# A change to a kernel

A Trainium2 kernel in Tile for eight cores. Each change is traced through the code before it is run; then its result is given, and at the end why.

## The inputs

From the reference program:

~~~python
D_MODEL = 2048
BATCH = 1
SEQ = 256
DEPTH = 1
GRID_W = 64
CTX_LEN = 256
EPS = 1e-6
ATT_HEADS = 16
ATT_KV_HEADS = 4
ATT_GROUP = ATT_HEADS // ATT_KV_HEADS
ATT_HEAD_DIM = 128
ATT_WIDTH = ATT_HEADS * ATT_HEAD_DIM
ATT_KV_WIDTH = ATT_KV_HEADS * ATT_HEAD_DIM
WINDOW = 128
Q_BLOCK = 128
ROPE_BASE = 10000.0
HG_HEADS = 16
HG_EXPAND = 128
HG_HEAD_V = 128
HG_FDIM = HG_HEADS * HG_EXPAND
HG_VDIM = HG_HEADS * HG_HEAD_V
CHUNK = 64
LB_REST_INIT = 1.5
N_BRANCH = 2
OFF_ATT_Q = 0
OFF_ATT_K = OFF_ATT_Q + ATT_WIDTH
OFF_ATT_V = OFF_ATT_K + ATT_KV_WIDTH
OFF_ATT_G = OFF_ATT_V + ATT_KV_WIDTH
OFF_HG_Q = OFF_ATT_G + ATT_WIDTH
OFF_HG_FF = OFF_HG_Q + HG_FDIM
OFF_HG_FB = OFF_HG_FF + HG_FDIM
OFF_HG_I = OFF_HG_FB + HG_FDIM
OFF_HG_G = OFF_HG_I + HG_VDIM
OFF_MERGE = OFF_HG_G + HG_VDIM
IN_COLS = OFF_MERGE + N_BRANCH * D_MODEL
kernel_name = 'hybrid_hgrn2_swa_sink_block'
_drawn_inputs = setup_float32
def setup_float32(seed: int = 0) -> dict:
    key = jax.random.key(0)
    ks = jax.random.split(key, 17)
    f32 = jnp.float32
    nrm = lambda k, shape: jax.random.normal(k, shape, dtype=f32)
    return {
        'x': nrm(ks[0], (BATCH, SEQ, D_MODEL)),
        'c': nrm(ks[1], (BATCH, D_MODEL)),
        'ctx': nrm(ks[2], (BATCH, CTX_LEN, D_MODEL)),
        'c_ctx': nrm(ks[3], (D_MODEL,)),
        'w_ada': nrm(ks[4], (DEPTH, D_MODEL, 3 * D_MODEL)) * (0.5 * D_MODEL ** -0.5),
        'b_ada': nrm(ks[5], (DEPTH, 3 * D_MODEL)) * 0.02,
        'norm_gain': 1.0 + 0.02 * nrm(ks[6], (DEPTH, D_MODEL)),
        'w_in': nrm(ks[7], (DEPTH, D_MODEL, IN_COLS)) * D_MODEL ** -0.5,
        'b_merge': nrm(ks[8], (DEPTH, N_BRANCH, D_MODEL)) * 0.02,
        'lb_logits_fwd': (0.1 * nrm(ks[9], (DEPTH + 1, HG_FDIM))).at[-1].add(LB_REST_INIT),
        'lb_logits_bwd': (0.1 * nrm(ks[10], (DEPTH + 1, HG_FDIM))).at[-1].add(LB_REST_INIT),
        'hgrn_norm_gain': 1.0 + 0.02 * nrm(ks[11], (DEPTH, HG_VDIM)),
        'w_o_hgrn': nrm(ks[12], (DEPTH, HG_VDIM, D_MODEL)) * HG_VDIM ** -0.5,
        'sink_logits': nrm(ks[13], (DEPTH, ATT_HEADS)) * 0.5,
        'w_o_attn': nrm(ks[14], (DEPTH, ATT_WIDTH, D_MODEL)) * ATT_WIDTH ** -0.5,
        'w_out': nrm(ks[15], (DEPTH, D_MODEL, D_MODEL)) * D_MODEL ** -0.5,
        'final_norm_gain': 1.0 + 0.02 * nrm(ks[16], (D_MODEL,)),
    }
def setup_float32(seed=0):
    import zlib
    import numpy as np
    out = dict(_drawn_inputs(seed))
    spreads = {}
    factors = {'ctx': 6.502,
     'c_ctx': 3.121,
     'b_ada': 5.965,
     'norm_gain': 8.0,
     'b_merge': 21.596,
     'lb_logits_fwd': 2.936,
     'lb_logits_bwd': 2.984,
     'hgrn_norm_gain': 39.943,
     'sink_logits': 8.0,
     'final_norm_gain': 8.418}
    for name, (base, spread) in spreads.items():
        noise = np.random.default_rng([zlib.crc32(name.encode()), seed]).standard_normal(out[name].shape)
        drawn = base * np.exp(spread * noise) if base else spread * noise
        out[name] = jnp.asarray(drawn.astype(out[name].dtype))
    for name, factor in factors.items():
        out[name] = (out[name] * factor).astype(out[name].dtype)
    return out
def setup_inputs():
    return {k: jnp.asarray(v).astype(jnp.bfloat16) for k, v in setup_float32(0).items()}
~~~

## The kernel

This version passes the check below.

~~~python
import contextlib
import numpy as np
import concourse.bass as bass
import concourse.tile as tile
from concourse import mybir
from concourse.replica_groups import get_cc_xor_peer_info
BF = mybir.dt.bfloat16
F32 = mybir.dt.float32
ALU = mybir.AluOpType
ACTF = mybir.ActivationFunctionType
N_CORES = 8
EIGHT = ("core_a", "core_b", "hbm")
OFF_Q, OFF_K, OFF_V, OFF_AG = 0, 2048, 2560, 3072
OFF_HQ, OFF_FF, OFF_FB, OFF_I, OFF_HG = 5120, 7168, 9216, 11264, 13312
OFF_MA, OFF_MB = 15360, 17408
EPS = 1e-6
SCALE = 128.0 ** -0.5
def input_shard_spec():
    return {
        "w_o_hgrn": (None, None, EIGHT),
        "w_o_attn": (None, None, EIGHT),
        "w_out": (None, None, EIGHT),
        "norm_gain": (None, EIGHT),
        "b_merge": (None, None, EIGHT),
        "lb_logits_fwd": (None, EIGHT),
        "lb_logits_bwd": (None, EIGHT),
        "hgrn_norm_gain": (None, EIGHT),
        "sink_logits": (None, EIGHT),
        "final_norm_gain": (EIGHT,),
        "ctx": (None, EIGHT, None),
    }
def _tables():
    import ml_dtypes
    bf = ml_dtypes.bfloat16
    t = np.arange(256)
    row, col = (t // 64).astype(np.float32), (t % 64).astype(np.float32)
    half = 64
    inv = (1.0 / (np.float32(10000.0) ** (np.arange(0, half, 2, dtype=np.float32) / np.float32(half)))).astype(np.float32)
    ar, ac = row[:, None] * inv[None, :], col[:, None] * inv[None, :]
    ang = np.concatenate([ar, ar, ac, ac], axis=-1).astype(np.float32)
    cos, sin = np.cos(ang).T.astype(np.float32), np.sin(ang).T.astype(np.float32)
    rope = np.concatenate([cos, sin], axis=1)
    flat = np.concatenate([np.ones_like(cos), np.zeros_like(sin)], axis=1)
    rope = np.ascontiguousarray(np.concatenate([rope, flat], axis=0))
    P = np.zeros((128, 128), np.float32)
    for i in range(32):
        P[i, 32 + i] = -1.0
        P[32 + i, i] = 1.0
        P[64 + i, 96 + i] = -1.0
        P[96 + i, 64 + i] = 1.0
    ident = np.eye(128, dtype=np.float32)
    s = np.arange(128)[:, None]
    tt = np.arange(128)[None, :]
    m0 = np.where(tt <= s, 0.0, -1e30)
    m1 = np.where(tt >= s, 0.0, -1e30)
    consts = np.concatenate([ident, P.T, m0, m1], axis=1).astype(bf)
    lm = np.zeros((128, 6, 32), np.float32)
    for p in range(128):
        a = p % 32
        for b in range(32):
            if a == b:
                lm[p, 0, b] = 1.0
            else:
                lvl = int(a ^ b).bit_length()
                lm[p, lvl, b] = 1.0
    masks = lm.reshape(128, 192).astype(bf)
    return rope, np.ascontiguousarray(consts), np.ascontiguousarray(masks)
def kernel(tc, ins, outs):
    nc = tc.nc
    rope_np, const_np, mask_np = _tables()
    rope_d = nc.inline_tensor(rope_np, name="rope_tab")
    const_d = nc.inline_tensor(const_np, name="const_tab")
    mask_d = nc.inline_tensor(mask_np, name="mask_tab")
    ctx_pools = []
    def pool(**kw):
        p = tc.tile_pool(**kw)
        ctx_pools.append(p)
        return p.__enter__()
    cst = pool(name="cst", bufs=1)
    wp = pool(name="wp", bufs=6)
    ps = pool(name="ps", bufs=1, space=bass.MemoryType.PSUM)
    def pp(shape, dt=F32, name="pp"):
        return ps.tile(shape, dt, tag="pp", name=name, bufs=3)
    def sm(shape, dt=F32, name="sm"):
        return ps.tile(shape, dt, tag="sm", name=name, bufs=4)
    def hg1(shape, dt=F32, name="hg1"):
        return ps.tile(shape, dt, tag="hg", name=name, bufs=1)
    def T(shape, dt, name, tag=None, bufs=None):
        return cst.tile(shape, dt, name=name, tag=tag or name, bufs=bufs)
    mod_all = T([128, 8, 8], F32, "mod_all")
    xgt = T([128, 2, 8, 256], BF, "xgt")
    xg = [xgt[:, e] for e in range(2)]
    cg = T([128, 8, 512], BF, "cg")
    kvo = T([128, 4096], BF, "kvo")
    kv_all = kvo[:, 0:4096].rearrange("p (r f) -> p r f", r=8)
    hb_all = T([128, 8, 512], BF, "hb_all")
    parts = (((0, 160), (160, 256)),) * 2
    ss_all = [T([128, 9, len(parts[t])], F32, "ss_all%d" % t) for t in range(2)]
    cg_flat = cg[:].rearrange("p r f -> p (r f)")
    xg_flat = xgt[:].rearrange("p e r f -> p (e r f)")
    ab_all = [cg_flat[:, t * 2048:(t + 1) * 2048].rearrange("p (r f) -> p r f", r=8) for t in range(2)]
    y_all = [[xg_flat[:, (t * 2 + j) * 1024:(t * 2 + j + 1) * 1024].rearrange("p (r f) -> p r f", r=8) for j in range(2)] for t in range(2)]
    o_all = [kvo[:, t * 2048:(t + 1) * 2048].rearrange("p (r f) -> p r f", r=8) for t in range(2)]
    w_in = ins["w_in"][0]
    w_ada = ins["w_ada"][0]
    b_ada = ins["b_ada"]
    def rows_of(ap):
        return ap.rearrange("(r c) -> r c", c=128)
    xo = T([64, 2048], BF, "xo")
    rows = T([38, 128], BF, "rows")
    rows2 = T([12, 128], BF, "rows2")
    consts = T([128, 512], BF, "consts")
    ident = consts[:, 0:128]
    rotT = consts[:, 128:256]
    pid = nc.sync.partition_id()
    nc.scalar.dma_start(out=xo[32:64, :], in_=ins["ctx"][0])
    nc.scalar.dma_start(out=consts[:], in_=const_d[:])
    nc.scalar.dma_start(out=rows[0:16, :], in_=rows_of(ins["c"][0, :]))
    nc.gpsimd.dma_start(out=rows[16:32, :], in_=rows_of(ins["c_ctx"][:]))
    nc.gpsimd.dma_start(out=rows[32:34, :], in_=rows_of(ins["norm_gain"][0, :]))
    nc.sync.dma_start(out=xo[0:32, :], in_=ins["x"][0, bass.ds(pid * 32, 32), :])
    nc.scalar.preload_act_table(ACTF.Tanh)
    pid_v = nc.vector.partition_id()
    half_v = (pid_v // 2) * 2
    def after(inst, on, why):
        tc.add_manual_dep(inst.ins, on.ins.name, mybir.DependencyInfo(mybir.DependencyClass.Sync, mybir.DependencyReason.DATA), reason=why)
    def wload(name, src, off, n=256, parts=1, on=None):
        w = wp.tile([128, 16, 256], BF, tag="w", name=name)
        v = src if off is None else src[:, bass.ds(off, n)]
        v = v.rearrange("(k p) c -> p k c", p=128)
        step = 16 // parts
        for i in range(parts):
            d = nc.sync.dma_start(out=w[:, i * step:(i + 1) * step, 0:n], in_=v[:, i * step:(i + 1) * step, :])
            g = on[i] if isinstance(on, list) else on
            if g is not None:
                after(d, g, "leave the queue free for the exchange")
        return w
    def hq_part(lo, hi):
        return nc.sync.dma_start(out=w_hq[:, lo:hi, :], in_=hq_src[:, lo:hi, :])
    w_sc = wload("w_sc", w_ada, pid * 256 + 2048)
    nc.sync.dma_start(out=rows[34:38, :], in_=b_ada[0, 0:4096].rearrange("(a b) -> a b", a=2)[:, bass.ds(pid * 256, 256)].rearrange("a (r c) -> a r c", c=128))
    w_sh = wp.tile([128, 16, 256], BF, tag="w", name="w_sh")
    sh_src = w_ada[:, bass.ds(pid * 256, 256)].rearrange("(k p) c -> p k c", p=128)
    for lo, hi in ((0, 12), (12, 16)):
        nc.sync.dma_start(out=w_sh[:, lo:hi, :], in_=sh_src[:, lo:hi, :])
    nc.sync.dma_start(out=rows2[0:4, :], in_=ins["lb_logits_fwd"][:].rearrange("l (r c) -> (l r) c", c=128))
    nc.sync.dma_start(out=rows2[4:8, :], in_=ins["lb_logits_bwd"][:].rearrange("l (r c) -> (l r) c", c=128))
    nc.sync.dma_start(out=rows2[8:12, :], in_=ins["b_merge"][0].rearrange("l (r c) -> (l r) c", c=128))
    w_hq = wp.tile([128, 16, 256], BF, tag="w", name="w_hq")
    hq_src = w_in[:, bass.ds(pid * 256 + OFF_HQ, 256)].rearrange("(k p) c -> p k c", p=128)
    hq_part(0, 3)
    warm_in = T([128, 512], BF, "warm_in")
    nc.vector.memset(warm_in[:], 0.0)
    mhalf = T([128, 8], F32, "mhalf")
    nc.gpsimd.memset(mhalf[:], -0.5)
    ones128 = T([128, 128], BF, "ones128")
    nc.vector.memset(ones128[:], 1.0)
    for t in range(2):
        nc.gpsimd.memset(ss_all[t][:], 1.0)
        nc.gpsimd.memset(ss_all[t][:, 8, :], EPS / len(parts[t]))
    zer = T([128, 256], F32, "zer")
    nc.gpsimd.memset(zer[:], 0.0)
    vmark = T([1, 2], F32, "vmark")
    nc.vector.tensor_copy(vmark[:, 0:1], zer[0:1, bass.ds(half_v, 1)])
    nc.vector.tensor_copy(vmark[:, 1:2], zer[0:1, bass.ds(half_v + 1, 1)])
    coll = tc.collective(
        replica_groups=[list(range(8))],
        shared_outs=[t[:] for t in (mod_all, xgt, cg, kvo, hb_all, *ss_all)],
        sems=15,
    )
    cc = coll.__enter__()
    def gather(i, dst, src):
        cc.remote_dma_broadcast_einops(dst, src, remote_sem=cc.sems[i], repeat="R p f -> S p R f")
        cc.wait_inc(cc.sems[i], 16, acquire=[dst])
    wps = hg1([128, 512], F32, "wps")
    def warm(n, on):
        for _ in range(n):
            w_ = nc.tensor.matmul(wps[:], warm_in[:, 0:128], warm_in[:], start=True, stop=True)
            if on is not None:
                after(w_, on, "keep the clock up until the exchange ends")
    warm(20, None)
    ss = T([64, 1], F32, "ss")
    rstd = T([64, 1], F32, "rstd")
    junk = T([128, 2048], BF, "junk")
    xoT = T([128, 2, 16, 32], BF, "xoT")
    nc.scalar.activation(junk[0:64, :], xo[:], ACTF.Square, accum_out=ss[:])
    nc.gpsimd.tensor_scalar(rstd[:], ss[:], 1.0 / 2048.0, EPS, ALU.mult, ALU.add)
    nc.gpsimd.tensor_tensor(rstd[:], rstd[:], mhalf[0:64, 0:1], ALU.pow)
    xs_op = nc.vector.tensor_scalar(xo[:], xo[:], rstd[:], None, ALU.mult)
    thc = T([32, 128], F32, "thc")
    nc.scalar.activation(thc[:], rows[0:32, :], ACTF.Tanh, scale=0.5)
    srow = T([32, 128], BF, "srow")
    nc.vector.scalar_tensor_tensor(srow[:], thc[:], 1.0, rows[0:32, :], ALU.add, ALU.mult)
    tps = sm([128, 64], BF, "tps")
    nc.tensor.transpose(tps[:, 0:32], srow[:], ident[0:32, 0:32])
    tp2 = sm([128, 64], BF, "tp2")
    tp2_mm = nc.tensor.transpose(tp2[:, 0:38], rows[:], ident[0:38, 0:38])
    cs = T([128, 2, 16], BF, "cs")
    with tc.issue_after(xs_op.ins):
        nc.vector.tensor_scalar(cs[:], tps[:, 0:32].rearrange("p (a b) -> p a b", a=2), 0.5, None, ALU.mult)
    tpx = sm([128, 16, 64], BF, "tpx")
    for k in range(16):
        tpx_mm = nc.tensor.transpose(tpx[:, k, :], xo[:, k * 128:(k + 1) * 128], ident[0:64, 0:64])
    tpv = tpx[:].rearrange("p k (h t) -> p h k t", h=2)
    x_out = nc.vector.tensor_copy(xoT[:, 0], tpv[:, 0])
    nc.scalar.copy(xoT[:, 1], tpv[:, 1])
    gather(1, xg[0], xoT[:, 0, 0:8].rearrange("p k t -> p (k t)"))
    own = T([128, 6], F32, "own")
    with tc.issue_after(x_out.ins):
        nc.vector.tensor_copy(own[:], tp2[:, 32:38])
    nc.vector.tensor_scalar(own[:, 4:6], own[:, 4:6], 1.0, None, ALU.add)
    mod_own = T([128, 8], F32, "mod_own")
    modp = pp([128, 2, 2], F32, "modp")
    for j in range(2):
        for k in range(16):
          with tc.issue_after(tpx_mm.ins):
            sc_mm = nc.tensor.matmul(modp[:, j, :], w_sc[:, k, j * 128:(j + 1) * 128], cs[:, :, k], start=(k == 0), stop=(k == 15))
    mods = [pp([128, 2], F32, "mods%d" % j) for j in range(2)]
    for lo, hi in ((0, 12), (12, 16)):
        for j in range(2):
            for k in range(lo, hi):
                m_mm = nc.tensor.matmul(mods[j][:], w_sh[:, k, j * 128:(j + 1) * 128], cs[:, :, k], start=(k == 0), stop=(k == 15))
    mod_v = mod_own[:].rearrange("p (j e) -> p j e", j=2)
    for j in range(2):
        a_op = nc.vector.tensor_scalar(mod_v[:, j, 0:2], modp[:, j, :], own[:, 4 + j:5 + j], own[:, j:j + 1], ALU.add, ALU.mult)
    for j in range(2):
        with tc.issue_after(a_op.ins):
            m_out = nc.vector.tensor_scalar(mod_v[:, j, 2:4], mods[j][:], own[:, 2 + j:3 + j], None, ALU.add)
    gather(0, mod_all[:], mod_own[:])
    warm(6, m_mm)
    w_ff = wp.tile([128, 16, 256], BF, tag="w", name="w_ff")
    ff_src = w_in[:, bass.ds(pid * 256 + OFF_FF, 256)].rearrange("(k p) c -> p k c", p=128)
    w_fb = wp.tile([128, 16, 256], BF, tag="w", name="w_fb")
    fb_src = w_in[:, bass.ds(pid * 256 + OFF_FB, 256)].rearrange("(k p) c -> p k c", p=128)
    for w_, src_, lo, hi in ((w_hq, hq_src, 3, 5), (w_hq, hq_src, 5, 8), (w_ff, ff_src, 0, 4), (w_ff, ff_src, 4, 8), (w_fb, fb_src, 0, 4), (w_fb, fb_src, 4, 8), (w_hq, hq_src, 8, 10), (w_hq, hq_src, 10, 12), (w_hq, hq_src, 12, 16), (w_ff, ff_src, 8, 11), (w_ff, ff_src, 11, 16), (w_fb, fb_src, 8, 16)):
        after(nc.sync.dma_start(out=w_[:, lo:hi, :], in_=src_[:, lo:hi, :]), m_mm, "leave the queue free for the exchange")
    w_ag = wload("w_ag", w_in, pid * 256 + OFF_AG, parts=2)
    half_ = pid // 2
    xT = T([128, 16, 512], BF, "xT")
    def modulate(half, src, lo=0, hi=16):
        ops = []
        for k in range(lo, hi):
            r, j = k // 2, k % 2
            a = mod_all[:, r, j * 4 + half: j * 4 + half + 1]
            b = mod_all[:, r, j * 4 + 2 + half: j * 4 + 3 + half]
            dst = xT[:, k, half * 256:(half + 1) * 256].rearrange("p (r t) -> p r t", r=8)
            v = src[k // 8][:, :, (k % 8) * 32:(k % 8 + 1) * 32]
            if k % 4 != 3:
                ops.append(nc.vector.tensor_scalar(dst, v, a, b, ALU.mult, ALU.add))
            else:
                ops.append(nc.scalar.activation(dst, v, ACTF.Identity, bias=b, scale=a))
        return ops
    def gated(fn, on):
        begin = len(nc.cur_bb.bb.instructions)
        fn()
        for i_ in nc.cur_bb.bb.instructions[begin:]:
            tc.add_manual_dep(i_, on.ins.name, mybir.DependencyInfo(mybir.DependencyClass.Sync, mybir.DependencyReason.DATA), reason="behind the first loads")
    mod_op = modulate(0, xg, 0, 8)
    gated(lambda: cc.remote_dma_broadcast_einops(xg[1], xoT[:, 0, 8:16].rearrange("p k t -> p (k t)"), remote_sem=cc.sems[6], repeat="R p f -> S p R f"), mod_op[6])
    cc.wait_inc(cc.sems[6], 16, acquire=[xg[1]])
    mod_op += modulate(0, xg, 8, 16)
    def proj_cm(w, j, cols, lo, hi, out):
        return [
            nc.tensor.matmul(out, w[:, k, j * 128:j * 128 + cols], xT[:, k, lo:hi], start=(k == 0), stop=(k == 15))
            for k in range(16)
        ]
    def proj_tm(w, c0, n, i, out):
        for k in range(16):
            mm = nc.tensor.matmul(out, xT[:, k, i * 128:(i + 1) * 128], w[:, k, c0:c0 + n], start=(k == 0), stop=(k == 15))
        return mm
    qs = T([128, 2, 256], F32, "qs")
    hqp = [pp([128, 512], F32, "hqp%d" % h) for h in range(2)]
    cons = {}
    def constants():
        half_mm = hq_mm
        with tc.issue_after(mod_op[6].ins), tc.issue_after(mod_op[7].ins), tc.issue_after(half_mm.ins):
            tp3 = pp([128, 64], BF, "tp3")
            nc.tensor.transpose(tp3[:, 0:12], rows2[:], ident[0:12, 0:12])
            r2 = T([128, 12], F32, "r2")
            nc.vector.tensor_copy(r2[:], tp3[:, 0:12])
            dl = T([128, 2, 2], F32, "dl")
            r2v = r2[:, 0:8].rearrange("p (d l h) -> p d l h", d=2, l=2)
            nc.vector.tensor_tensor(dl[:], r2v[:, :, 0, :], r2v[:, :, 1, :], ALU.subtract)
            thl = T([128, 2, 2], F32, "thl")
            nc.scalar.activation(thl[:], dl[:], ACTF.Tanh, scale=0.5)
            c2 = T([128, 2, 2], F32, "c2")
            c1 = T([128, 2, 2], F32, "c1")
            nc.vector.tensor_scalar(c2[:], thl[:], -0.25, 0.25, ALU.mult, ALU.add)
            nc.vector.tensor_scalar(c1[:], c2[:], -1.0, 1.0, ALU.mult, ALU.add)
            nc2 = T([128, 2, 2], F32, "nc2")
            nc.vector.tensor_scalar(nc2[:], c2[:], -1.0, None, ALU.mult)
            bmh = T([128, 4], F32, "bmh")
            nc.vector.tensor_scalar(bmh[:], r2[:, 8:12], 0.5, None, ALU.mult)
        cons.update(c1=c1, c2=c2, nc2=nc2, bmh=bmh)
    fps = [[sm([128, 512], F32, "f%dp%d" % (d, h)) for h in range(2)] for d in range(2)]
    mm_ = hq_mm = None
    for lo in (0, 8):
        for ps_, w_ in ((hqp, w_hq), (fps[0], w_ff), (fps[1], w_fb)):
            with contextlib.ExitStack() as st:
                if mm_ is not None:
                    st.enter_context(tc.issue_after(mm_.ins))
                for k in range(lo, lo + 8):
                    for h in range(2):
                        mm_ = nc.tensor.matmul(ps_[h][:, 0:256], w_[:, k, h * 128:(h + 1) * 128], xT[:, k, 0:256], start=(k == 0), stop=(k == 15))
            if ps_ is hqp:
                hq_mm = mm_
            if ps_ is fps[0] and lo == 0:
                constants()
    fx0_mm = mm_
    c1, c2, nc2, bmh = (cons[n_] for n_ in ("c1", "c2", "nc2", "bmh"))
    begin = len(nc.cur_bb.bb.instructions)
    cc.remote_dma_broadcast_einops(cg[:], xoT[:, 1].rearrange("p k t -> p (k t)"), remote_sem=cc.sems[2], repeat="R p f -> S p R f")
    for i_ in nc.cur_bb.bb.instructions[begin:]:
        tc.add_manual_dep(i_, hq_mm.ins.name, mybir.DependencyInfo(mybir.DependencyClass.Sync, mybir.DependencyReason.DATA), reason="behind the first loads")
    cmark = T([1, 2], F32, "cmark")
    c_out = nc.gpsimd.tensor_copy(cmark[:], xT[0:1, 12, 0:2])
    after(c_out, hq_mm, "behind the exchange")
    w_kv = wload("w_kv", w_in, half_ * 128 + (pid % 2) * 512 + OFF_K, n=128, on=c_out)
    rkv = T([128, 512], F32, "rkv")
    after(nc.sync.dma_start(out=rkv[:], in_=rope_d[bass.ds((pid % 2) * 128, 128), :]), c_out, "behind the exchange")
    w_q = wload("w_q", w_in, pid * 256 + OFF_Q, on=c_out)
    rope = T([128, 512], F32, "rope")
    after(nc.sync.dma_start(out=rope[:], in_=rope_d[0:128, :]), c_out, "behind the exchange")
    masks = T([128, 192], BF, "masks")
    after(nc.sync.dma_start(out=masks[:], in_=mask_d[:]), c_out, "behind the exchange")
    w_i = wload("w_i", w_in, pid * 256 + OFF_I)
    hgain = T([128, 256], BF, "hgain")
    after(nc.sync.dma_start(out=hgain[:], in_=ins["hgrn_norm_gain"][0, :].partition_broadcast(128)), c_out, "behind the exchange")
    sink = T([128, 2], BF, "sink")
    after(nc.sync.dma_start(out=sink[:], in_=ins["sink_logits"][0, :].partition_broadcast(128)), c_out, "behind the exchange")
    w_hg = wload("w_hg", w_in, pid * 256 + OFF_HG)
    w_gt = wload("w_gt", w_ada, pid * 256 + 4096)
    bgr = T([128, 256], BF, "bgr")
    after(nc.sync.dma_start(out=bgr[:], in_=b_ada[0, bass.ds(pid * 256 + 4096, 256)].partition_broadcast(128)), c_out, "behind the exchange")
    for h in range(2):
        th = T([128, 256], F32, "thq%d" % h, "t1k", 6)
        nc.scalar.activation(th[:], hqp[h][:, 0:256], ACTF.Tanh, scale=0.5)
        nc.vector.scalar_tensor_tensor(qs[:, h, :], th[:], 1.0, hqp[h][:, 0:256], ALU.add, ALU.mult)
    Q0 = T([128, 2, 256], BF, "Q0")
    nc.scalar.copy(Q0[:], qs[:])
    FX = T([128, 2, 2, 256], F32, "FX")
    QC = T([128, 2, 2, 256], F32, "QC", "junk")
    KC = T([128, 2, 2, 256], F32, "KC")
    FC = T([128, 2, 2, 257], F32, "FC")
    nc.gpsimd.memset(FC[:, 0, :, 256:257], 1.0)
    nc.gpsimd.memset(FC[:, 1, :, 0:1], 1.0)
    def f_x_post(d, ps_):
        for h in range(2):
            th = T([128, 256], F32, "thf%d%d" % (d, h), "t1k", 6)
            nc.scalar.activation(th[:], ps_[h][:, 0:256], ACTF.Tanh, scale=0.5)
            c1s, c2s, n2s = c1[:, d, h:h + 1], c2[:, d, h:h + 1], nc2[:, d, h:h + 1]
            nc.vector.tensor_scalar(FX[:, d, h, :], th[:], c2s, c1s, ALU.mult, ALU.add)
            nc.gpsimd.tensor_scalar(KC[:, d, h, :], th[:], n2s, c2s, ALU.mult, ALU.add)
            nc.vector.tensor_tensor(QC[:, d, h, :], qs[:, h, :], FX[:, d, h, :], ALU.mult)
    c_mms = []
    def f_ctx(d, w):
        ps_ = [sm([128, 512], F32, "fpc%d" % h) for h in range(2)]
        c_mms.clear()
        for k in range(16):
            for h in range(2):
                last = nc.tensor.matmul(ps_[h][:, 0:256], w[:, k, h * 128:(h + 1) * 128], xT[:, k, 256:512], start=(k == 0), stop=(k == 15))
                c_mms.append(last)
        for h in range(2):
            th = T([128, 256], F32, "thc%d%d" % (d, h), "t1k", 6)
            nc.scalar.activation(th[:], ps_[h][:, 0:256], ACTF.Tanh, scale=0.5)
            fc = T([128, 256], F32, "fc%d%d" % (d, h), "t1k", 6)
            nc.vector.tensor_scalar(fc[:], th[:], c2[:, d, h:h + 1], c1[:, d, h:h + 1], ALU.mult, ALU.add)
            if d == 0:
                nc.vector.tensor_tensor_scan(FC[:, 0, h, 0:256][:, ::-1], fc[:, ::-1], zer[:], 1.0, ALU.mult, ALU.add)
            else:
                nc.vector.tensor_tensor_scan(FC[:, 1, h, 1:257], fc[:], zer[:], 1.0, ALU.mult, ALU.add)
        return last
    f_x_post(0, fps[0])
    f_x_post(1, fps[1])
    gates = T([128, 2048], F32, "gates")
    gh = gates[:, 0:512].rearrange("p (a b) -> p a b", a=2)
    ga = gates[:, 512:1024].rearrange("p (h t) -> p h t", h=2)
    sg = gates[:, 1024:2048].rearrange("p (a b c) -> p a b c", a=2, b=2)
    agp = [pp([128, 512], F32, "agp%d" % h) for h in range(2)]
    for h in range(2):
        with tc.issue_after(mm_.ins):
            mm_ = proj_cm(w_ag, h, 128, 0, 256, agp[h][:, 0:256])[-1]
    cc.wait_inc(cc.sems[2], 16, acquire=[cg[:]])
    mod1 = modulate(1, (cg[:, :, 0:256], cg[:, :, 256:512]))
    with tc.issue_after(mod1[14].ins), tc.issue_after(mod1[15].ins):
        for h in range(2):
            th = T([128, 256], F32, "tha%d" % h, "t1k", 6)
            nc.scalar.activation(th[:], agp[h][:, 0:256], ACTF.Tanh, scale=0.5)
            nc.vector.scalar_tensor_tensor(ga[:, h, :], th[:], 1.0, agp[h][:, 0:256], ALU.add, ALU.mult)
    with tc.issue_after(mm_.ins):
        fl_ = f_ctx(0, w_ff)
    kp = pp([128, 512], F32, "kp")
    with tc.issue_after(fl_.ins):
        fl_ = proj_cm(w_kv, 0, 128, 0, 512, kp[:])[-1]
    kraw = T([128, 256], BF, "kraw")
    kv_own = T([128, 512], BF, "kv_own")
    nc.scalar.copy(kraw[:], kp[:, 0:256])
    kfl = T([128, 256], F32, "kfl", "t1k", 6)
    nc.scalar.copy(kfl[:], kp[:, 0:256])
    nc.scalar.copy(kv_own[:, 256:512], kp[:, 256:512])
    qT = T([128, 2, 256], BF, "qT")
    q_raw, q_flt = [], []
    def rotated(out, raw, flt, tab, on, nm):
        with tc.issue_after(on.ins):
            rt = sm([128, 512], F32, nm + "rt")
            nc.tensor.matmul(rt[:, 0:256], rotT, raw, start=True, stop=True)
        t1 = T([128, 256], F32, nm + "t1", "t1k", 6)
        t2 = T([128, 256], F32, nm + "t2", "t1k", 6)
        nc.vector.tensor_tensor(t1[:], flt, tab[:, 0:256], ALU.mult)
        nc.vector.tensor_tensor(t2[:], rt[:, 0:256], tab[:, 256:512], ALU.mult)
        return nc.vector.tensor_tensor(out, t1[:], t2[:], ALU.add)
    with tc.issue_after(fl_.ins):
        fl_ = f_ctx(1, w_fb)
    with tc.high_priority(offset=400):
        rotated(kv_own[:, 0:256], kraw[:], kfl[:], rkv, c_mms[6], "k")
        gather(3, kv_all, kv_own[:])
        k_out = nc.gpsimd.tensor_copy(cmark[:], kv_own[0:1, 0:2])
    def project_q(h):
        qp = pp([128, 512], F32, "qp")
        mms = proj_cm(w_q, h, 128, 0, 256, qp[:, 0:256])
        q_raw.append(T([128, 256], BF, "qraw%d" % h))
        nc.scalar.copy(q_raw[h][:], qp[:, 0:256])
        q_flt.append(T([128, 256], F32, "qfl%d" % h, "t1k", 6))
        nc.scalar.copy(q_flt[h][:], qp[:, 0:256])
        return mms
    def rotate_q(h, on):
        return rotated(qT[:, h, :], q_raw[h][:], q_flt[h][:], rope, on, "q%d" % h)
    with tc.issue_after(fl_.ins):
        mms = project_q(0)
    w_ma = wload("w_ma", w_in, pid * 256 + OFF_MA, on=k_out)
    w_mb = wload("w_mb", w_in, pid * 256 + OFF_MB)
    fgain = T([128, 256], BF, "fgain")
    after(nc.sync.dma_start(out=fgain[:], in_=ins["final_norm_gain"][:].partition_broadcast(128)), c_out, "behind the exchange")
    w_oa = wload("w_oa", ins["w_o_attn"][0], None)
    w_oh = wload("w_oh", ins["w_o_hgrn"][0], None)
    w_ot = wload("w_ot", ins["w_out"][0], None)
    x_own = T([128, 2, 256], BF, "x_own")
    after(nc.sync.dma_start(out=x_own[:], in_=ins["x"][0, :, bass.ds(pid * 256, 256)].rearrange("(t p) c -> p t c", p=128)), c_out, "behind the exchange")
    kT = T([128, 512], BF, "kT")
    vT = T([128, 512], BF, "vT")
    nc.vector.tensor_copy(kT[:], kv_all[:, bass.ds(half_v, 1), :].rearrange("p r f -> p (r f)"))
    v_out = nc.vector.tensor_copy(vT[:], kv_all[:, bass.ds(half_v + 1, 1), :].rearrange("p r f -> p (r f)"))
    q_out = rotate_q(0, project_q(1)[3])
    hgs = T([128, 256], F32, "hgs")
    hs_ = nc.gpsimd.tensor_scalar(hgs[:], hgain[:], 0.5, 0.0, ALU.mult, ALU.add)
    after(hs_, q_out, "not ahead of its load")
    wc = T([128, 2, 2, 256], BF, "wc")
    nc.gpsimd.tensor_tensor(wc[:, 0], FC[:, 0, :, 1:257], FC[:, 0, :, 0:256], ALU.subtract)
    nc.gpsimd.tensor_tensor(wc[:, 1], FC[:, 1, :, 0:256], FC[:, 1, :, 1:257], ALU.subtract)
    MQ, MK = {}, {}
    KS = T([128, 2, 256], BF, "KS")
    nc.vector.tensor_tensor(KS[:], KC[:, 0], KC[:, 1], ALU.add)
    def view(ap, off, dims):
        return bass.AP(ap.tensor, ap.offset + off, [list(ap.ap[0])] + dims)
    def mixed(t, c, f0):
        return view(t[:], f0 * c, [[512 + (c if f0 == 0 else -c), 2], [2 * c, 256 // c], [1, c]])
    def landed(t, c, f0):
        return view(t[:], f0 * c, [[c if f0 == 0 else -c, 2], [2 * c, 256 // c], [1, c]])
    def totals(t, n, f0):
        return view(t, f0, [[4 * n + (1 if f0 == 0 else -1), 2], [2, 2 * n], [0, 128 // n]])
    Tc = FX[:]
    for lvl in range(9):
        with contextlib.ExitStack() as st:
            for m_ in mod1[14:] + ([k_out] if lvl > 3 else []):
                st.enter_context(tc.issue_after(m_.ins))
            c = 1 << lvl
            if lvl < 8:
                mq = T([128, 2, 256], BF, "mq%d" % lvl)
                mk = T([128, 2, 256], BF, "mk%d" % lvl)
                nc.vector.tensor_copy(landed(mq, c, 1), mixed(QC, c, 1))
                nc.gpsimd.tensor_copy(landed(mk, c, 0), mixed(KC, c, 0))
                MQ[lvl], MK[lvl] = mq, mk
                n = 256 // (2 * c)
                Tv = Tc.rearrange("p d h (n f) -> p d h n f", f=2)
                nc.vector.tensor_tensor(mixed(QC, c, 1), mixed(QC, c, 1), totals(Tc, n, 0), ALU.mult)
                if lvl < 7:
                    nc.gpsimd.tensor_tensor(mixed(KC, c, 0), mixed(KC, c, 0), totals(Tc, n, 1), ALU.mult)
                    Tn = T([128, 2, 2, n], F32, "Tn%d" % lvl)
                    nc.vector.tensor_tensor(Tn[:], Tv[:, :, :, :, 0], Tv[:, :, :, :, 1], ALU.mult)
                    Tc = Tn[:]
    QF = T([128, 2, 2, 256], BF, "QF")
    nc.vector.tensor_copy(QF[:], QC[:])
    Vh = T([128, 4, 384], BF, "Vh")
    v_mm = []
    def values(i):
        p = pp([128, 512], F32, "vp")
        for k in range(16):
            lt = xT[:, k, i * 128:(i + 1) * 128]
            mm = nc.tensor.matmul(p[:, 0:256], lt, w_i[:, k, :], start=(k == 0), stop=(k == 15))
            if i == 0 and k == 3:
                rotate_q(1, mm)
        v_mm.append(mm)
        nc.scalar.copy(Vh[:, i, 0:256], p[:, 0:256])
    wt = T([128, 2, 4, 128], BF, "wt")
    values(0)
    for i in range(2):
        with tc.issue_after(v_mm[i].ins):
            tp = hg1([128, 4, 128], BF, "wtp")
            for d in range(2):
                for h in range(2):
                    tv_mm = nc.tensor.transpose(tp[:, d * 2 + h, :], wc[:, d, h, i * 128:(i + 1) * 128], ident)
            nc.vector.tensor_copy(wt[:, i], tp[:])
        with tc.issue_after(tv_mm.ins):
            values(i + 1)
    with tc.issue_after(v_mm[2].ins):
        tv = hg1([128, 4, 128], BF, "tv")
        for i in range(4):
            tv_mm = nc.tensor.transpose(tv[:, i, :], vT[:, i * 128:(i + 1) * 128], ident)
        tv_out = nc.vector.tensor_copy(Vh[:, :, 256:384], tv[:])
    with tc.issue_after(tv_mm.ins):
        values(3)
    csf = T([128, 16], F32, "csf")
    csf_ = nc.gpsimd.tensor_copy(csf[:], cs[:, 0, :])
    after(csf_, q_out, "not ahead of the chain")
    bgt = T([128, 256], F32, "bgt")
    bgt_ = nc.gpsimd.tensor_scalar(bgt[:], bgr[:], 0.5, 0.0, ALU.mult, ALU.add)
    after(bgt_, q_out, "not ahead of the chain")
    gacc = T([128, 4, 256], F32, "gacc", "FX")
    gsp = T([128, 2, 256], BF, "gsp")
    gtmp = T([128, 4, 256], F32, "gtmp", "xo")
    def part(lo):
        nc.gpsimd.tensor_tensor(gtmp[:], w_gt[:, lo:lo + 4, :], csf[:, lo:lo + 4].unsqueeze(2).to_broadcast([128, 4, 256]), ALU.mult)
        nc.gpsimd.tensor_tensor(gtmp[:, 0:2, :], gtmp[:, 0:2, :], gtmp[:, 2:4, :], ALU.add)
    part(8)
    nc.gpsimd.tensor_tensor(gacc[:, 2, :], gtmp[:, 0, :], gtmp[:, 1, :], ALU.add)
    part(12)
    nc.gpsimd.tensor_tensor(gacc[:, 3, :], gtmp[:, 0, :], gtmp[:, 1, :], ALU.add)
    with tc.issue_after(v_out.ins):
        for k in range(8):
            if k < 2:
                nc.vector.tensor_scalar(gacc[:, k, :], w_gt[:, k, :], csf[:, k:k + 1], None, ALU.mult)
            else:
                nc.vector.scalar_tensor_tensor(gacc[:, k % 2, :], w_gt[:, k, :], csf[:, k:k + 1], gacc[:, k % 2, :], ALU.mult, ALU.add)
    D1 = sm([128, 4, 4, 32], F32, "D1")
    D2 = sm([128, 2, 4, 32], F32, "D2")
    A0 = sm([128, 2, 256], F32, "A0")
    A1 = sm([128, 2, 256], F32, "A1")
    AS = (A0, A1)
    with tc.issue_after(v_mm[3].ins):
        for h in range(2):
            nc.tensor.matmul(A0[:, h, 128:256], MK[7][:, h, 0:128], MQ[7][:, h, 128:256], start=True, stop=True)
            nc.tensor.matmul(A1[:, h, 0:128], MK[7][:, h, 128:256], MQ[7][:, h, 0:128], start=True, stop=True)
            for t in range(2):
                sl = slice(t * 128, (t + 1) * 128)
                nc.tensor.matmul(AS[t][:, h, sl], MK[6][:, h, sl], MQ[6][:, h, sl], start=True, stop=True)
        for h in range(2):
            for t in range(2):
                for b in range(2):
                    lo = t * 128 + b * 64
                    nc.tensor.matmul(AS[t][b * 64:(b + 1) * 64, h, lo:lo + 64], MK[5][:, h, lo:lo + 64], MQ[5][:, h, lo:lo + 64], start=True, stop=True)
        for ci in range(6):
            mq = Q0 if ci == 0 else MQ[ci - 1]
            mk = KS if ci == 0 else MK[ci - 1]
            for h in range(2):
                for t in range(2):
                    for g in range(4):
                        lo = t * 128 + g * 32
                        dst = D1[g * 32:(g + 1) * 32, ci, h * 2 + t, :] if ci < 4 else D2[g * 32:(g + 1) * 32, ci - 4, h * 2 + t, :]
                        d_mm = nc.tensor.matmul(dst, mk[:, h, lo:lo + 32], mq[:, h, lo:lo + 32], start=True, stop=True)
    A_sb = T([128, 2, 2, 256], BF, "A_sb")
    nc.scalar.copy(A_sb[:, 0], A0[:])
    nc.vector.tensor_copy(A_sb[:, 1], A1[:])
    dm = T([128, 6, 4, 32], BF, "dm")
    mv = masks[:].rearrange("p (c t) -> p c t", c=6)
    nc.vector.tensor_tensor(dm[:, 0:4], D1[:], mv[:, 0:4, :].unsqueeze(2).to_broadcast([128, 4, 4, 32]), ALU.mult)
    nc.vector.tensor_tensor(dm[:, 4:6], D2[:], mv[:, 4:6, :].unsqueeze(2).to_broadcast([128, 2, 4, 32]), ALU.mult)
    d3 = T([128, 3, 4, 32], BF, "d3")
    nc.vector.tensor_tensor(d3[:], dm[:, 0:3], dm[:, 3:6], ALU.add)
    d1 = T([128, 4, 32], BF, "d1")
    nc.vector.tensor_tensor(d1[:], d3[:, 0], d3[:, 1], ALU.add)
    for g in range(4):
        rows_ = slice(g * 32, (g + 1) * 32)
        for t in range(2):
            lo = t * 128 + g * 32
            nc.vector.tensor_tensor(
                A_sb[rows_, t, :, lo:lo + 32],
                d1[rows_].rearrange("p (h t) c -> p h t c", h=2)[:, :, t, :],
                d3[rows_, 2].rearrange("p (h t) c -> p h t c", h=2)[:, :, t, :], ALU.add)
    for i in range(2):
        p = pp([128, 512], F32, "hgp")
        hg_mm = proj_tm(w_hg, 0, 256, i, p[:, 0:256])
        th = T([128, 256], F32, "thg%d" % i, "t1k", 6)
        nc.scalar.activation(th[:], p[:, 0:256], ACTF.Tanh, scale=0.5)
        nc.vector.scalar_tensor_tensor(gh[:, i, :], th[:], 1.0, p[:, 0:256], ALU.add, ALU.mult)
        nc.gpsimd.tensor_tensor(gh[:, i, :], gh[:, i, :], hgs[:], ALU.mult)
    S0 = T([128, 4, 128], BF, "S0")
    sp = hg1([128, 4, 128], F32, "sp")
    for d in range(2):
        for h in range(2):
            for i in range(2):
                nc.tensor.matmul(sp[:, d * 2 + h, :], wt[:, i, d * 2 + h, :], Vh[:, 2 + i, h * 128:(h + 1) * 128], start=(i == 0), stop=(i == 1))
    nc.scalar.copy(S0[:], sp[:])
    op = hg1([128, 2, 2, 128], F32, "op")
    oss = T([128, 4], F32, "oss")
    ojunk = T([128, 128], BF, "ojunk")
    for t in range(2):
        sl = slice(t * 128, (t + 1) * 128)
        for h in range(2):
            hs = slice(h * 128, (h + 1) * 128)
            o = op[:, t, h, :]
            nc.tensor.matmul(o, QF[:, 0, h, sl], S0[:, h, :], start=True, stop=False)
            nc.tensor.matmul(o, QF[:, 1, h, sl], S0[:, 2 + h, :], start=False, stop=False)
            nc.tensor.matmul(o, A_sb[:, 0, h, sl], Vh[:, 0, hs], start=False, stop=False)
            nc.tensor.matmul(o, A_sb[:, 1, h, sl], Vh[:, 1, hs], start=False, stop=True)
    for t in range(2):
        for h in range(2):
            nc.scalar.activation(ojunk[:], op[:, t, h, :], ACTF.Square, accum_out=oss[:, t * 2 + h:t * 2 + h + 1])
    orst = T([128, 4], F32, "orst")
    nc.gpsimd.tensor_scalar(orst[:], oss[:], 1.0 / (4 * 128.0), EPS, ALU.mult, ALU.add)
    nc.gpsimd.tensor_tensor(orst[:], orst[:], mhalf[:, 0:4], ALU.pow)
    nc.gpsimd.tensor_scalar(orst[:], orst[:], 0.5, 0.0, ALU.mult, ALU.add)
    hbr = T([128, 2, 256], BF, "hbr")
    for t in range(2):
        for h in range(2):
            hs = slice(h * 128, (h + 1) * 128)
            nc.vector.scalar_tensor_tensor(hbr[:, t, hs], op[:, t, h, :], orst[:, t * 2 + h:t * 2 + h + 1], gh[:, t, hs], ALU.mult, ALU.mult)
    with tc.high_priority(offset=260):
        nsink = T([128, 2], F32, "nsink")
        ns_ = nc.vector.tensor_scalar(nsink[:], sink[:], -1.0, None, ALU.mult)
        after(ns_, q_out, "not ahead of its load")
        mx = T([128, 4], F32, "mx")
        nm = T([128, 4], F32, "nm")
        den = T([128, 4], F32, "den")
        snk = T([128, 4], F32, "snk")
        ab_own = T([128, 2, 256], BF, "ab_own")
        prs = []
        for n in range(4):
            t, h = n // 2, n % 2
            s = sm([128, 512], F32, "sc")
            other = slice(128, 256) if t == 0 else slice(0, 128)
            mk_ = consts[:, 256:384] if t == 0 else consts[:, 384:512]
            with contextlib.ExitStack() as st:
                if n == 0:
                    st.enter_context(tc.issue_after(d_mm.ins))
                nc.tensor.matmul(s[:], qT[:, h, t * 128:(t + 1) * 128], kT[:], start=True, stop=False, skip_group_check=True)
            nc.tensor.matmul(s[:, other], ident, mk_, start=False, stop=True, skip_group_check=True)
            nc.vector.reduce_max(mx[:, n:n + 1], s[:], axis=mybir.AxisListType.X)
            nc.vector.tensor_scalar(nm[:, n:n + 1], mx[:, n:n + 1], -SCALE, nsink[:, h:h + 1], ALU.mult, ALU.min)
            pr = T([128, 512], BF, "pr%d" % n)
            prs.append(pr)
            nc.scalar.activation(pr[:], s[:], ACTF.Exp, bias=nm[:, n:n + 1], scale=SCALE, accum_out=den[:, n:n + 1])
            nc.scalar.activation(snk[:, n:n + 1], nsink[:, h:h + 1], ACTF.Exp, bias=nm[:, n:n + 1], scale=-1.0)
            nc.vector.tensor_scalar(den[:, n:n + 1], den[:, n:n + 1], snk[:, n:n + 1], 2.0, ALU.add, ALU.mult)
            nc.vector.reciprocal(den[:, n:n + 1], den[:, n:n + 1])
        for t in range(2):
            pt = T([128, 4, 2, 128], BF, "pt%d" % t)
            for h in range(2):
                n = t * 2 + h
                pr = prs[n]
                nc.vector.tensor_scalar(pr[:], pr[:], den[:, n:n + 1], None, ALU.mult)
                tp = sm([128, 4, 128], BF, "ptp")
                for j in range(4):
                    nc.tensor.transpose(tp[:, j, :], pr[:, j * 128:(j + 1) * 128], ident)
                nc.vector.tensor_copy(pt[:, :, h, :], tp[:])
            o = sm([128, 2, 128], F32, "oat")
            for j in range(4):
                nc.tensor.matmul(o[:].rearrange("p h t -> p (h t)"), Vh[:, j, 256:384], pt[:, j].rearrange("p h t -> p (h t)"), start=(j == 0), stop=(j == 3))
            ab_op = nc.vector.tensor_tensor(ab_own[:, t, :].rearrange("p (h t) -> p h t", h=2), o[:], ga[:, :, t * 128:(t + 1) * 128], ALU.mult)
            cc.remote_dma_broadcast_einops(ab_all[t], ab_own[:, t, :], remote_sem=cc.sems[5], repeat="R p f -> S p R f")
        cc.wait_inc(cc.sems[5], 32, acquire=list(ab_all))
    def merge(b, j):
        p = pp([128, 512], F32, "mp")
        proj_cm((w_ma, w_mb)[b], j, 128, 0, 256, p[:, 0:256])
        return nc.scalar.activation(sg[:, b, j, :], p[:, 0:256], ACTF.Tanh, bias=bmh[:, b * 2 + j:b * 2 + j + 1], scale=0.5)
    merge(0, 0)
    merge(0, 1)
    merge(1, 0)
    hb_own = T([128, 512], BF, "hb_own")
    tph = hg1([128, 512], BF, "tph")
    for h in range(2):
        for t in range(2):
            nc.tensor.transpose(tph[:, h * 256 + t * 128:h * 256 + (t + 1) * 128], hbr[:, t, h * 128:(h + 1) * 128], ident)
    nc.vector.tensor_copy(hb_own[:], tph[:])
    gather(4, hb_all[:], hb_own[:])
    sg_op = merge(1, 1)
    with tc.issue_after(sg_op.ins):
        nc.scalar.preload_act_table(ACTF.Sqrt)
    with tc.issue_after(ab_op.ins):
        nc.vector.tensor_tensor(gacc[:, 0:2, :], gacc[:, 0:2, :], gacc[:, 2:4, :], ALU.add)
        nc.vector.tensor_tensor(gacc[:, 0, :], gacc[:, 0, :], gacc[:, 1, :], ALU.add)
        nc.vector.tensor_copy(gsp[:, 0, :], gacc[:, 0, :])
        nc.vector.tensor_tensor(gsp[:, 1, :], gacc[:, 0, :], gsp[:, 0, :], ALU.subtract)
    with tc.issue_after(hg_mm.ins):
        gp = sm([128, 256], F32, "gp")
        for e in range(2):
            nc.tensor.matmul(gp[:], ones128[:], gsp[:, e, :], start=(e == 0), stop=(e == 1))
        gt = T([128, 256], F32, "gt")
        nc.vector.scalar_tensor_tensor(gt[:], gp[:], 0.5, bgt[:], ALU.mult, ALU.add)
    def gate_w_out(on, *ks):
        with contextlib.ExitStack() as st:
            if on is not None:
                st.enter_context(tc.issue_after(on.ins))
            for k in ks:
                nc.vector.tensor_tensor(w_ot[:, k:k + 2, :], w_ot[:, k:k + 2, :], gt[:].unsqueeze(1).to_broadcast([128, 2, 256]), ALU.mult)
    gate_w_out(None, 0, 2, 4, 6, 8)
    yb = T([128, 2, 256], F32, "yb", "wc")
    for j in range(2):
        p = pp([128, 512], F32, "yp")
        for t in range(2):
            for k in range(16):
                nc.tensor.matmul(p[:, t * 128:(t + 1) * 128], w_oa[:, k, j * 128:(j + 1) * 128], ab_all[t][:, k // 2, (k % 2) * 128:(k % 2 + 1) * 128], start=(k == 0), stop=(k == 15))
        yb_op = nc.vector.scalar_tensor_tensor(yb[:, j, :], sg[:, 1, j, :], 1.0, p[:, 0:256], ALU.add, ALU.mult)
    gate_w_out(yb_op, 10)
    y_own = T([128, 2, 2, 128], BF, "y_own")
    ya = T([128, 2, 2, 128], F32, "ya", "wt")
    for t in range(2):
        sl = slice(t * 128, (t + 1) * 128)
        for j in range(2):
            p = pp([128, 512], F32, "yp2")
            for k in range(16):
                lo = (k % 2) * 256 + t * 128
                nc.tensor.matmul(p[:, 0:128], w_oh[:, k, j * 128:(j + 1) * 128], hb_all[:, k // 2, lo:lo + 128], start=(k == 0), stop=(k == 15))
            nc.vector.scalar_tensor_tensor(ya[:, t, j, :], sg[:, 0, j, sl], 1.0, p[:, 0:128], ALU.add, ALU.mult)
            y_op = nc.vector.tensor_tensor(y_own[:, t, j, :], ya[:, t, j, :], yb[:, j, sl], ALU.add)
            cc.remote_dma_broadcast_einops(y_all[t][j], y_own[:, t, j, :], remote_sem=cc.sems[(7 if j == 0 else 13) + t], repeat="R p f -> S p R f")
            cc.wait_inc(cc.sems[(7 if j == 0 else 13) + t], 16, acquire=[y_all[t][j]])
            if t == 0:
                gate_w_out(y_op, 12 + 2 * j)
    o_own = T([128, 2, 256], BF, "o_own")
    ss_own = [T([128, len(parts[t])], F32, "ss_own%d" % t) for t in range(2)]
    fs = T([128, 2], F32, "fs")
    junk2 = T([128, 256], BF, "junk2")
    def collect(t):
        for arm in tc.SwitchCoreId([mybir.EngineType.Pool], n=128):
            r = arm.logical % 8
            if r:
                to = get_cc_xor_peer_info(arm.logical, r)
                oa_, ob_ = [(9 + t, o_all[t][:, r, lo:hi], o_own[:, t, lo:hi]) for lo, hi in parts[t]]
                for sem, dst, src in (oa_, (11 + t, ss_all[t][:, r, :], ss_own[t][:]), ob_):
                    cc.remote_dma(dst, src, remote_sem=cc.sems[sem], pid=to.peer_pid, routing_id=to.peer_routing_id, dma_engine_mask=to.peer_dma_mask)
            else:
                n = sum(bin(get_cc_xor_peer_info(arm.logical + i, i).peer_dma_mask).count("1") for i in range(1, 8))
                cc.wait_inc(cc.sems[11 + t], n, acquire=[ss_all[t][:]])
                cc.wait_inc(cc.sems[9 + t], 2 * n, acquire=[o_all[t]])
    def rms(t):
        nc.vector.tensor_reduce(fs[:, t:t + 1], ss_all[t][:], mybir.AxisListType.XY, ALU.add)
        nc.vector.reciprocal(fs[:, t:t + 1], fs[:, t:t + 1])
        nc.scalar.activation(fs[:, t:t + 1], fs[:, t:t + 1], ACTF.Sqrt)
    for t in range(2):
        for e, (lo, hi) in enumerate(parts[t]):
            p = pp([128, 512], F32, "zp")
            with contextlib.ExitStack() as st:
                if t or e:
                    st.enter_context(tc.issue_after(z_mm.ins))
                for n, k in enumerate([*range(0, 16, 2), *range(1, 16, 2)]):
                    nc.tensor.matmul(p[:, 0:hi - lo], y_all[t][k % 2][:, k // 2, :], w_ot[:, k, lo:hi], start=(n == 0), stop=False)
                z_mm = nc.tensor.matmul(p[:, 0:hi - lo], ident, x_own[:, t, lo:hi], start=False, stop=True)
            def squares():
                return nc.scalar.activation(junk2[:, lo:hi], p[:, 0:hi - lo], ACTF.Square, scale=2048.0 ** -0.5, accum_out=ss_own[t][:, e:e + 1])
            if e:
                sq_op = squares()
            o_op = nc.vector.tensor_tensor(o_own[:, t, lo:hi], p[:, 0:hi - lo], fgain[:, lo:hi], ALU.mult)
            if not e:
                o_first = o_op
                squares()
                if t:
                    with tc.issue_after(o_op.ins):
                        rms(0)
        with tc.issue_after(o_op.ins):
            nc.vector.tensor_copy(ss_all[t][:, 0, :], ss_own[t][:])
            nc.vector.tensor_copy(o_all[t][:, 0, :], o_own[:, t, :])
        collect(t)
        if t:
            rms(t)
    res = T([128, 2, 2048], BF, "res", "gates")
    for t, b, m, e, on in ((0, 0, 2, 2, (o_first,)), (0, 2, 4, 4, (o_op, sq_op)), (0, 4, 6, 8, (o_op, sq_op)), (1, 0, 2, 2, (o_op, sq_op)), (1, 2, 6, 8, (o_op, sq_op))):
        with contextlib.ExitStack() as st:
            for i_ in on:
                st.enter_context(tc.issue_after(i_.ins))
            rv = res[:, t, :].rearrange("p (r c) -> p r c", r=8)
            nc.vector.tensor_scalar(rv[:, b:m], o_all[t][:, b:m], fs[:, t:t + 1], None, ALU.mult)
            if m < e:
                nc.scalar.activation(rv[:, m:e], o_all[t][:, m:e], ACTF.Identity, scale=fs[:, t:t + 1])
            nc.sync.dma_start(out=outs[0][0, t * 128:(t + 1) * 128, b * 256:e * 256], in_=res[:, t, b * 256:e * 256])
    coll.__exit__(None, None, None)
    for p in reversed(ctx_pools):
        p.__exit__(None, None, None)
~~~

## The check

Each version is built for the chip and then run in the instruction-level simulator with its race detector on. The run must end, and the outputs must be finite and agree with the reference within bounds. A version can fail by a data race, a semaphore race, a deadlock, NaN or inf, wrong values, a read of memory that it has not written, or a refusal by the build. The simulator fills memory that was never written with NaN and refuses most reads of bytes that still belong to an earlier tile. Tile gives a tile its slot at its first write; tiles of one tag take their slots in the order in which the code first writes them, while other ready work may be reordered; a deadlock over slots is found when the kernel is built.

## Change 1, to the kernel above

~~~diff
--- before.py
+++ after.py
@@ -115,10 +115,10 @@
     pid = nc.sync.partition_id()
     nc.scalar.dma_start(out=xo[32:64, :], in_=ins["ctx"][0])
     nc.scalar.dma_start(out=consts[:], in_=const_d[:])
-    nc.scalar.dma_start(out=rows[0:16, :], in_=rows_of(ins["c"][0, :]))
+    nc.gpsimd.dma_start(out=rows[0:16, :], in_=rows_of(ins["c"][0, :]))
     nc.gpsimd.dma_start(out=rows[16:32, :], in_=rows_of(ins["c_ctx"][:]))
     nc.gpsimd.dma_start(out=rows[32:34, :], in_=rows_of(ins["norm_gain"][0, :]))
-    nc.sync.dma_start(out=xo[0:32, :], in_=ins["x"][0, bass.ds(pid * 32, 32), :])
+    nc.scalar.dma_start(out=xo[0:32, :], in_=ins["x"][0, bass.ds(pid * 32, 32), :])
     nc.scalar.preload_act_table(ACTF.Tanh)
     pid_v = nc.vector.partition_id()
     half_v = (pid_v // 2) * 2
~~~

### Trace

1. The diff has one hunk with two altered lines.
 - Line one: the load of `rows[0:16, :]` from `ins["c"]` moves from `nc.scalar` to `nc.gpsimd`. Tile `rows` is [38,128] BF, tag `rows`.
 - Line two: the load of `xo[0:32, :]` from `ins["x"][0, bass.ds(pid * 32, 32), :]` moves from `nc.sync` to `nc.scalar`. Tile `xo` is [64,2048] BF. The index uses `pid`.
 - No PSUM bank, named semaphore, shape or tag changes.

2. First line, legality. The source is `rows_of(ins["c"][0, :])`, 2048 elements read as [16,128]. Both sides are BF, so there is no cast, and the destination is 16 SBUF partitions. The two following lines already load rows 16..31 and 32..33 from `nc.gpsimd` in the same form. The Trainium skill's DMA page, "DMA: Bandwidth & Descriptors", puts plain copies within what the software descriptor path does. The offset is static, so no register is needed. This operand is legal.

3. First line, ordering. Does a reader still get rows 0..15? `nc.scalar.activation(thc[:], rows[0:32, :], ...)` and `nc.vector.scalar_tensor_tensor(srow[:], ..., rows[0:32, :], ...)` read them, and `nc.tensor.transpose(tp2[:, 0:38], rows[:], ...)` reads rows 0..37. The writers are 0:16, 16:32, 32:34 on gpsimd and 34:38 on sync, which are disjoint. Tile generates the semaphore waits from tile accesses, so a reader on another engine waits for the DMA whatever queue issues it. Rows 0..15 still have a writer before the first read. Closed.

4. Second line, bytes and order. For core 0 the source is x rows 0..31, for core 3 rows 96..127, and for core 7 rows 224..255, inside SEQ = 256. The destination is partitions 0..31, disjoint from `xo[32:64, :]` loaded from ctx. The reader `nc.scalar.activation(junk[0:64, :], xo[:], ...)` is on the engine that now issues the DMA. Issue order there is not completion, but the tracked dependency on `xo` supplies the wait. It is a plain BF copy with 2048-element rows, legal on the ACT queue. No slot changes, as `gtmp` still takes tag `xo` later. No race here.

5. Second line, the index. Where does `pid` live? It is made by `pid = nc.sync.partition_id()`. The offset `pid * 32` is a run-time value, different on each core, so the issuing sequencer must form the address from a register. The Trainium skill's overview page, "Trainium Architecture — The Big Picture", states that each engine has its own instruction stream and NX sequencer. The programming model keeps values per engine: a register becomes a value through `nc.<engine>.snap(reg)`, and expressions are lowered to register operations on an engine. The value `pid` therefore belongs to SP.

6. Does any printed line use `pid` off the sync engine? `wload` issues through `nc.sync.dma_start`, as do `hq_part`, `sh_src`, `ff_src`, `fb_src`, `rows[34:38]`, `rkv`, `bgr` and `x_own`. Every DMA of the passing code with a `pid` offset is on sync. On vector, `kT` and `vT` are cut with `half_v`, from the separate `pid_v = nc.vector.partition_id()`, although `pid // 2` is the same number. The Pool part selects its core through `tc.SwitchCoreId([mybir.EngineType.Pool], n=128)`. Each engine obtains its own copy.

7. Does something give ACT a copy? Searching for `nc.scalar.partition_id()` finds none, and no line carries the SP value to ACT. After the change the ACT DMA names an expression over an SP register. An instruction on ACT has no such operand to lower, so lowering should stop at this instruction while the kernel is being built. Were it lowered anyway, ACT would read its own unset register and load a wrong slice; no printed line shows whether the builder instead materialises the value on every engine.

8. Neighbours. On ACT, the DMA stands before `preload_act_table(ACTF.Tanh)` and only delays it. On gpsimd, one more small DMA precedes the memsets of `mhalf` and `ss_all`. Neither needs an order that was removed.

9. Ranking. The queue moves themselves are sound in bytes, shape and waits. The deciding point is the register-valued offset `pid * 32`, computed for SP and used by an ACT instruction. It is met on every schedule and before simulation, so the forecast is a refusal by the build; wrong values from a wrong slice are the weaker alternative.

Verdict before the run: the build refuses it (chance of passing: 14 in 100).

### Result

The version was refused by the build.

~~~text
AssertionError: Invalid engine Activation for AP AP(tensor=DRamTensorHandle(name='x', shape=VecI64([1, 256, 2048]), dtype=dt.bfloat16, base_partition=0, manual_sbuf_range=None, manual_base_name=None, donated_from=None), offset=RuntimeValue(val=BinaryOp(left=RuntimeValue(val=BinaryOp(left=RuntimeValue(val=RegisterHandle(name="SP_tmp_partition_id_114", engine=SP), min_val=0, max_val=7, guaranteed_mod_val=0, out_of_modulus=1), right=RuntimeValue(val=32, min_val=32, max_val=32, guaranteed_mod_val=0, out_of_modulus=32), op=mult), min_val=0, max_val=224, guaranteed_mod_val=0, out_of_modulus=32), right=RuntimeValue(val=2048, min_val=2048, max_val=2048, guaranteed_mod_val=0, out_of_modulus=2048), op=mult), min_val=0, max_val=458752, guaranteed_mod_val=0, out_of_modulus=2048), ap=[[2048, 32], [1, 2048]], const_val=None, runtime_checks=(), dep_tracking_offset=None)
~~~

## Trying a fix

Step 7 found this fault. The message's engine Activation is the queue of the changed `xo[0:32, :]` load; `SP_tmp_partition_id_114`, times 32 and times 2048, is `pid * 32` over rows of `x`. ACT needs its own id, as `pid_v` gives vector; the other `pid` loads stay on sync.

~~~diff
--- before.py
+++ after.py
@@ -119,5 +119,6 @@
     nc.gpsimd.dma_start(out=rows[16:32, :], in_=rows_of(ins["c_ctx"][:]))
     nc.gpsimd.dma_start(out=rows[32:34, :], in_=rows_of(ins["norm_gain"][0, :]))
-    nc.scalar.dma_start(out=xo[0:32, :], in_=ins["x"][0, bass.ds(pid * 32, 32), :])
+    pid_a = nc.scalar.partition_id()
+    nc.scalar.dma_start(out=xo[0:32, :], in_=ins["x"][0, bass.ds(pid_a * 32, 32), :])
     nc.scalar.preload_act_table(ACTF.Tanh)
     pid_v = nc.vector.partition_id()
~~~

The offset becomes an expression over an ACT register with the same range, 0 to 224, so the engine matches and each core still loads its own 32 rows. Tile waits for both parts of `xo`. The new risks are one more register on ACT and a different schedule, which might uncover an ordering fault near the exchanges. Both weigh little; for the first, vector already does the same with `pid_v`. Chance of passing: 90 in 100.

The patched version passed the check.

The run confirms that an id made on ACT is accepted in the load of `xo[0:32, :]`, and that no race or wrong value lay behind the refusal; the patched version was not run on a chip. The patch cures the fault for the check and keeps both queue moves. It costs one more id on ACT. Returning the load to `nc.sync` would also end the mismatch, but drop that move.

## Why change 1 failed

The rule comes from the message: an access pattern whose offset rests on a register must be used on the engine that owns the register. Before the change the `xo[0:32, :]` load and the other DMAs with a `pid` offset were on `nc.sync`, where `pid` is made, and vector used its own `pid_v`. The load of `rows[0:16, :]` has a static offset, so it has no such register.

On a chip. The build refuses this version, so no program exists and nothing reaches a chip.

The trace in hindsight. The forecast was right. Step 7, which found no `nc.scalar.partition_id()`, decided it, on the ground laid by steps 5 and 6. The result settles step 7's open doubt: the builder does not materialise the SP value on ACT, and it does not silently lower the wrong register either. The refused build left steps 2 to 4 unsettled. The patched version keeps both loads on their new queues and passes, which bears those steps out for the check. One remark in step 6 does not hold: `pid // 2` is not the number that cuts `kT` and `vT`, because `half_v` is `(pid_v // 2) * 2`, for instance 2 against 1 on core 3. The forecast does not depend on it, since the point there is that vector uses a value of its own.

To carry over. When a DMA or any other instruction is moved to another engine, check whether one of its access patterns contains a run-time value such as `pid`, and whether that value was made on the new engine.
